# A change to a kernel

A Trainium2 kernel in raw Bass. Each change is traced through the code before it is run; then its result is given, and at the end why.

## The inputs

From the reference program:

~~~python
D_MODEL = 2048
BATCH = 1
SEQ = 256
DEPTH = 1
DEC_BATCH = 8
DEC_SEQ = 8
PAST_LEN = 2048
PAGE_SIZE = 128
HEAD_DIM = 128
CONV_WIDTH = (D_MODEL * 3) // 8
POOL_WIDTH = D_MODEL // 4
CHUNK_WIDTH = D_MODEL - CONV_WIDTH - POOL_WIDTH
CONV_K = 3
CHUNK = 128
N_CHUNK_HEADS = CHUNK_WIDTH // HEAD_DIM
POOL_WINDOWS = (2, 4, 8, 16)
N_POOL_GROUPS = len(POOL_WINDOWS)
POOL_GROUP_DIM = POOL_WIDTH // N_POOL_GROUPS
POOL_BUF = max(POOL_WINDOWS) - 1
IN_WIDTH = 3 * CONV_WIDTH + 2 * CHUNK_WIDTH + POOL_WIDTH
N_EXPERT_GROUPS = 4
EXPERTS_PER_GROUP = 4
N_EXPERTS = N_EXPERT_GROUPS * EXPERTS_PER_GROUP
TOP_K_EXPERT = 2
D_EXPERT = D_MODEL // 4
ALPHA = (2 * DEPTH) ** 0.25
BETA = (8 * DEPTH) ** -0.25
LN_EPS = 1e-5
kernel_name = "hybrid_conv_chunkmlp_pool_hmoe_step"
_drawn_inputs = setup_inputs
def setup_inputs(seed: int = 0) -> dict:
    key = jax.random.key(seed)
    ks = jax.random.split(key, 26)
    f = jnp.float32
    nrm = lambda k, s: jax.random.normal(k, s, f)
    return {
        "x_prompt": nrm(ks[0], (BATCH, SEQ, D_MODEL)),
        "x_sample": nrm(ks[1], (DEC_BATCH, DEC_SEQ, D_MODEL)),
        "state_conv": nrm(ks[2], (DEPTH, DEC_BATCH, CONV_K - 1, CONV_WIDTH)),
        "state_pool": nrm(ks[3], (DEPTH, DEC_BATCH, POOL_BUF, POOL_WIDTH)),
        "w_in": nrm(ks[4], (DEPTH, D_MODEL, IN_WIDTH)) * D_MODEL ** -0.5,
        "conv_w": nrm(ks[5], (DEPTH, CONV_K, CONV_WIDTH)) * CONV_K ** -0.5,
        "sgu_ln_g": 1.0 + 0.1 * nrm(ks[6], (DEPTH, CHUNK_WIDTH)),
        "sgu_ln_b": 0.01 * nrm(ks[7], (DEPTH, CHUNK_WIDTH)),
        "sgu_w": nrm(ks[8], (DEPTH, N_CHUNK_HEADS, CHUNK, CHUNK)) * CHUNK ** -0.5,
        "sgu_b": 1.0 + 0.1 * nrm(ks[9], (DEPTH, N_CHUNK_HEADS, CHUNK)),
        "pool_w": nrm(ks[10], (DEPTH, N_POOL_GROUPS, POOL_GROUP_DIM, POOL_GROUP_DIM)) * POOL_GROUP_DIM ** -0.5,
        "pool_scale": 1.0 + 0.1 * nrm(ks[11], (DEPTH, POOL_WIDTH)),
        "w_out": nrm(ks[12], (DEPTH, D_MODEL, D_MODEL)) * (D_MODEL ** -0.5 * BETA),
        "ln1_g": 1.0 + 0.1 * nrm(ks[13], (DEPTH, D_MODEL)),
        "ln1_b": 0.01 * nrm(ks[14], (DEPTH, D_MODEL)),
        "router_group_w": nrm(ks[15], (DEPTH, D_MODEL, N_EXPERT_GROUPS)) * D_MODEL ** -0.5,
        "router_group_b": 0.01 * nrm(ks[16], (DEPTH, N_EXPERT_GROUPS)),
        "router_expert_w": nrm(ks[17], (DEPTH, D_MODEL, N_EXPERTS)) * D_MODEL ** -0.5,
        "router_expert_b": 0.01 * nrm(ks[18], (DEPTH, N_EXPERTS)),
        "expert_w_gate": nrm(ks[19], (DEPTH, N_EXPERTS, D_MODEL, D_EXPERT)) * D_MODEL ** -0.5,
        "expert_w_up": nrm(ks[20], (DEPTH, N_EXPERTS, D_MODEL, D_EXPERT)) * D_MODEL ** -0.5,
        "expert_w_down": nrm(ks[21], (DEPTH, N_EXPERTS, D_EXPERT, D_MODEL)) * (D_EXPERT ** -0.5 * BETA),
        "ln2_g": 1.0 + 0.1 * nrm(ks[22], (DEPTH, D_MODEL)),
        "ln2_b": 0.01 * nrm(ks[23], (DEPTH, D_MODEL)),
    }
def setup_inputs(seed=0):
    import zlib
    import numpy as np
    out = dict(_drawn_inputs(seed))
    spreads = {}
    factors = {'sgu_ln_b': 5.804,
     'ln1_b': 3.563,
     'router_group_b': 8.0,
     'router_expert_b': 14.886,
     'ln2_b': 5.779}
    for name, (base, spread) in spreads.items():
        noise = np.random.default_rng([zlib.crc32(name.encode()), seed]).standard_normal(out[name].shape)
        drawn = base * np.exp(spread * noise) if base else spread * noise
        out[name] = __import__('jax').numpy.asarray(drawn.astype(out[name].dtype))
    for name, factor in factors.items():
        out[name] = (out[name] * factor).astype(out[name].dtype)
    return out
~~~

## The kernel

This version passes the check below. Parts that the changes do not touch are left out, as marked.

~~~python
import concourse.bass as bass
from concourse import mybir
FP32 = mybir.dt.float32
F32R = mybir.dt.float32r
INT32 = mybir.dt.int32
ALU = mybir.AluOpType
ACT = mybir.ActivationFunctionType
AXX = mybir.AxisListType.X
P = 128
ALPHA = 2 ** 0.25
EPS = 1e-5
class Tally:
    def __init__(self, sem):
        self.sem, self.value, self.base, self.per = sem, 0, 0, None
    def inc(self, instruction):
        instruction.then_inc(self.sem, 1)
        self.value = self.value + 1
        self.base += 1
        return self.value
    def enter(self, turn, per):
        self.start, self.per = self.base, per
        self.value = self.base + turn * per
    def leave(self, turns):
        assert self.base - self.start == self.per, (self.base - self.start, self.per)
        self.base = self.value = self.start + self.per * turns
def hybrid_trunk_kernel(nc, x_prompt, x_sample, state_conv, state_pool, w_in, conv_w, sgu_ln_g,
# ... lines 27 to 30 left out
    D = x_prompt.shape[2]
    SEQ = x_prompt.shape[1]
    NB, NT = x_sample.shape[0:2]
    NTOK = SEQ + NB * NT
    TILES = [(0, P), (P, P), (SEQ, NTOK - SEQ)]
    KT = D // P
    CONV = state_conv.shape[3]
    POOL = state_pool.shape[3]
    CHW = D - CONV - POOL
    CT, HT, PT = CONV // P, CHW // P, POOL // P
    PBUF = state_pool.shape[2]
    NG, NE = rg_w.shape[2], re_w.shape[2]
    EG = NE // NG
    F = w_gate.shape[3]
    FT = F // P
    GW = 2 * P
    CK = 8
    CH = CK * GW
    RING = 3
    G_P, G_V, G_U, G_H, G_C, G_B, G_O = 0, 2, 5, 8, 11, 14, 17
    G_END = G_O + D // GW
# ... lines 52 to 57 left out
    USE = {name: n for n, name in enumerate(uses)}
    USE_O = len(uses)
    C = 64
    HD = D // 2
    HK = KT // 2
    FH = F // 2
    PAIRS = 4
    UNITS = PAIRS + FT // 2
    SLOTS = 9
    FIRST = 11
    EARLY = 5
    RP = 32
    RQ = P // RP
    NR = NG + NE
    BIG = 4096.0
    KB = 1024
    base = (nc.sbuf_base + 63) // 64 * 64
    def at(name, offset, shape, dt=FP32):
        return nc.alloc_sbuf_tensor_at(name, shape, dt, offset=base + offset, align_bytes=4)
    RAW0 = 0
    RING_HI = RAW0 + 24 * KB
# ... lines 79 to 81 left out
    XA = T0 + 24 * KB
    XT_B = KT * NTOK * 4
    YT_HI0, YT_LO0 = XA + 2 * XT_B, XA + 3 * XT_B
    MISC = XA + 4 * XT_B + 6 * KB
# ... lines 86 to 91 left out
    aln_b = at("aln_b", RAW0 + 8 * KB, [P, D])
    xg = [at("xg0", MISC - 8 * KB, [P, D]), at("xg1", TOK0 + 16 * KB, [P, D])]
    w_hi = [at(f"w_hi{s}", RING_HI + s * 8 * KB, [P, CH], F32R) for s in range(RING)]
    w_lo = [at(f"w_lo{s}", RAW0 + s * 8 * KB, [P, CH], F32R) for s in range(RING)]
# ... lines 96 to 100 left out
    ROW = NTOK * 4
    ZW = 2 + SEQ + NB * (2 + NT)
    PW = PBUF + SEQ + NB * (PBUF + NT)
# ... lines 104 to 131 left out
    LATE = XA + 24 * KB
# ... lines 133 to 139 left out
    CO = MISC + PT * ROW
    ident = at("ident", CO, [P, P])
    before = at("before", CO + 512, [P, P])
    ones = at("ones", CO + 1024, [P, P])
    slots = at("slots", CO + 1536, [P, P])
    parT = at("parT", CO + 2048, [P, 3 * CT + PT])
    rcount = at("rcount", CO + 2144, [P, 16])
# ... lines 147 to 151 left out
    slots_i = at("slots_i", CO + 1536, [P, P], INT32)
    xstats = at("xstats", MISC, [P, 3, 8, 6])
    rg_nat = at("rg_nat", LATE + 7680, [P, KT, NG])
    re_nat = at("re_nat", LATE + 7936, [P, KT, NE])
    rw = at("rw", LATE + 8960, [P, KT, RP])
    rwb = at("rwb", LATE + 11008, [P, KT, NR])
    sums = at("sums", LATE + 12288, [P, 2, NR])
    rbias = at("rbias", LATE + 12544, [1, NR])
    zT = at("zT", YT_HI0, [P, KT, NTOK])
    beaten = at("beaten", YT_HI0 + 20 * KB, [P, 3 * (NG + 1), 4, 8])
    lgT = at("lgT", LATE + 13 * KB, [P, 3 * P])
    G0 = YT_HI0
    xT = at("xT", G0, [P, 2, PAIRS, 4, C])
    y_sb = at("y_sb", G0 + 8 * KB, [P, HD])
    group_slot = at("group_slot", G0 + 12 * KB, [P, 3, P])
    order = at("order", G0 + 13 * KB + 512, [P, EG, C])
    gated = at("gated", G0 + 15 * KB + 512, [P, EG, 2, C])
    gatedT = at("gatedT", G0 + 17 * KB + 512, [P, EG, P])
    a_sb = at("a_sb", G0 + 19 * KB + 512, [P, FH])
    aT = at("aT", G0 + 20 * KB + 512, [P, FT // 2, 2, C])
    last_aT = at("last_aT", G0 + 13 * KB + 512, [P, FT // 2, 2, C])
    last_y = at("last_y", G0, [P, HD])
    all_silu = at("all_silu", MISC - 16 * KB, [P, F])
    all_act = at("all_act", MISC - 14 * KB, [P, F])
    all_actT = at("all_actT", MISC - 12 * KB, [P, FT, P])
    small = [MISC + 576]
    def little(name, shape, dt=FP32):
        n = 4
        for d in shape[1:]:
            n *= d
        t = at(name, small[0], shape, dt)
        small[0] += n
        assert small[0] <= CO
        return t
    LG = NG + 1
    logits = little("logits", [P, 3, NR])
    offset = little("offset", [P, 3, NR])
    both = little("both", [P, 2, NR])
    fold = little("fold", [P, NR])
    FACTS = 3 + 2 * EG
    facts = little("facts", [P, 3, NG, FACTS])
    group_rank = little("group_rank", [P, 3, NG])
    told = little("told", [P, NG, FACTS])
    token_i = little("token_i", [P, 3], INT32)
    token = little("token", [P, 3])
    earlier = little("earlier", [P, 4, 4])
# ... lines 198 to 206 left out
    gb_nat = little("gb_nat", [P, 2, KT])
    gbT = little("gbT", [P, 2, 2, HK])
    norm_bias = little("norm_bias", [P, 3])
    count_max = little("count_max", [P, 1])
# ... lines 211 to 224 left out
    ps = nc.alloc_psum_tensor("ps", [P, 8, 512], FP32)
    S = nc.alloc_semaphore
# ... lines 227 to 266 left out
    gatedT_full, gatedT_ready = S("gatedT_full"), S("gatedT_ready")
    xT_full, xT_ready = S("xT_full"), S("xT_ready")
# ... lines 269 to 283 left out
    z_dram = nc.dram_tensor("z_rows", (NTOK, D), FP32).ap()
    def tb(n):
        return n % 2, n // 2 + 1
    def wait_read(eng, *names):
        for name in names:
            b, full = tb(USE[name])
            eng.wait_ge(tb_free[b], full)
    def wait_group_read(eng, g):
        eng.wait_ge(pair_free[g % 3], g // 3 + 1)
    win_v = w_in[0].rearrange("(p t) n -> p t n", t=KT)
    wout_v = w_out[0].rearrange("(j p) n -> p j n", p=P)
    COL_P, COL_V = 3 * CONV + 2 * CHW, 3 * CONV + CHW
    x_tiles = [x_prompt[0, 0:P, :], x_prompt[0, P:SEQ, :], x_sample.rearrange("b t d -> (b t) d")]
    HALF_O = (1, 0)
    def wait_alone(eng, sem, value, turns):
        eng.wait_ge(sem, value)
        eng.sem_inc(turns, 1)
    def small_inputs(sp):
# ... lines 302 to 310 left out
        for b in range(NB):
            sp.dma_start(wsb_nat[NT * b:NT * (b + 1), :, NT * b:NT * (b + 1)],
                          sgu_w[0][:, 0:NT, 0:NT].rearrange("h t s -> t h s")).then_inc(sgu_in, 16)
        sp.dma_start(sg_g[:, :], sgu_ln_g[0:1, :].to_broadcast([P, CHW])).then_inc(gb_in, 16)
        sp.dma_start(sg_b[:, :], sgu_ln_b[0:1, :].to_broadcast([P, CHW])).then_inc(gb_in, 16)
        sp.dma_start(new_pool_sample[0][:, 0:PBUF - NT, :], state_pool[0][:, NT:PBUF, :])\
           .then_inc(copy_out, 16)
# ... lines 318 to 320 left out
    ORDER = [(0, u) for u in range(PAIRS)]
# ... lines 322 to 324 left out
    AT = {unit: i for i, unit in enumerate(ORDER)}
    DMAS = [2 if u < PAIRS else 1 for e, u in ORDER]
    def slot(i):
        return i if i < FIRST else (i - FIRST) % SLOTS
    def all_in(i):
        return 16 * sum(DMAS[n] for n in range(i + 1) if slot(n) == slot(i))
    def units_used(i):
        return i - FIRST + 1 if i < FIRST + SLOTS else i - SLOTS + 1
    def load_half(sp, i, n):
        e, u = ORDER[i]
        s, h, c = slot(i), u // 2, 4 * (u % 2)
        src = (gate_v, up_v)[n]
        sp.dma_start(gu_w[s][:, n, :].rearrange("p (c f) -> p c f", c=4), src[:, e, h, c:c + 4, :])\
          .then_inc(unit_full[s], 16)
    def sp_program(sp):
        def load_x(i):
            m = TILES[i][1]
            sp.dma_start(tok[0:m, i, :], x_tiles[i]).then_inc(x_in[i], 16)
# ... lines 343 to 345 left out
        for c in range(2 * G_O):
# ... lines 347 to 352 left out
            sp.dma_start(raw[c % 3][:, :].rearrange("p (t n) -> p t n", t=CK),
                         win_v[:, CK * h:CK * h + CK, col:col + GW]).then_inc(raw_full[c % 3], 16)
            if c in (12, 16, 20, 24):
                load_half(sp, (c - 12) // 8, (c - 12) // 4 % 2)
        for o in range(16):
# ... lines 358 to 360 left out
            sp.dma_start(raw[c % 3][:, :].rearrange("p (t n) -> p t n", t=CK),
                         wout_v[:, CK * h:CK * h + CK, col:col + GW]).then_inc(raw_full[c % 3], 16)
            if 4 <= o < 10:
                if o == 4:
# ... lines 365 to 369 left out
    def pool_program(pool):
# ... lines 371 to 378 left out
        pool.affine_select(out=before[:, :], in_=ones[:, :], compare_op=ALU.is_gt, fill=0.0,
                           base=0, pattern=[[1, P]], channel_multiplier=-1).then_inc(pool_const, 1)
        pool.tensor_copy(slots[:, :], slots_i[:, :]).then_inc(pool_const, 1)
        pool.tensor_copy(rcount[:, :], rcount_i[:, :]).then_inc(pool_const, 1)
        pool.wait_ge(sgu_in, 16 * (1 + NB))
# ... lines 384 to 389 left out
    def group_products(pe, g, acts, halves, turn=0, turns_at=0, wait_half=None, between=None):
        hi, lo = acts
        pair = g % 3
        if g >= 3:
            pe.wait_ge(pair_free[pair], g // 3 + turn * (turns_at // 3))
        for n in range(2):
            if n and wait_half:
                pe.wait_ge(*wait_half)
            k = (2 * g + n) % 3
# ... lines 399 to 440 left out
    def pe_mixer(pe):
        def bank_of(n, add=0):
            b, full = tb(n)
            if n >= 2:
                pe.wait_ge(tb_free[b], full - 1 + add)
            return b, ps[:, TB0 + b, :]
# ... lines 447 to 457 left out
        X, Y = (xT_hi, xT_lo), (yT_hi, yT_lo)
# ... lines 459 to 461 left out
        b, bank = bank_of(USE["par"])
# ... lines 463 to 465 left out
        b, bank = bank_of(USE["spool"])
# ... lines 467 to 470 left out
        b, bank = bank_of(USE["sconv"])
# ... lines 472 to 481 left out
        b, bank = bank_of(USE["pout0"])
# ... lines 483 to 486 left out
        b, bank = bank_of(USE["pout1"])
# ... lines 488 to 497 left out
        b, bank = bank_of(USE["wsb"])
# ... lines 499 to 512 left out
        def mix_head(h):
            b, bank = bank_of(USE[f"mix{h}"])
            head = slice(P * h, P * (h + 1))
            for c in range(2):
                pe.matmul(bank[:, P * c:P * (c + 1)], vtok[:, c, head], wsT[:, h, :], start=True, stop=True)
            pe.matmul(bank[:, SEQ:NTOK], vtok[0:64, 2, head], wsbT[:, h, :], start=True, stop=True)\
              .then_inc(tb_full[b], 1)
        def heads_between(k):
            if k == 0:
                pe.wait_ge(vn_ready, 3)
            if k % 2 == 0 and k // 2 < HT:
                mix_head(k // 2)
# ... lines 525 to 560 left out
    def split_hi(act, c, turn=0, per=0):
        k = c % 3
        act.wait_ge(raw_full[k], 16 * (c // 3 + 1) + turn * (16 * per // 3))
        if c >= RING:
            act.wait_ge(w_used, c - RING + 1 + turn * per)
        act.activation(w_hi[k][:, :], raw[k][:, :], ACT.Copy).then_inc(hi_ready, 1)
    def split_lo(dve, c, turn=0, per=0):
        k = c % 3
        if c == 0:
            dve.wait_ge(first_half, 1)
        dve.wait_ge(hi_ready, c + 1 + turn * per)
        dve.tensor_tensor(w_lo[k][:, :], raw[k][:, :], w_hi[k][:, :].bitcast(FP32), ALU.subtract)\
           .then_inc(lo_ready, 1)
    def store_z(eng, k, cols):
        for n in (USE_O + 2 * (k - 1), USE_O + 2 * (k - 1) + 1):
            b, full = tb(n)
            eng.wait_ge(tb_free[b], full)
        for i, (t0, m) in enumerate(TILES):
            eng.dma_start(z_dram[t0:t0 + m, cols], tok[0:m, i, cols]).then_inc(z_stored, 16)
    def act_mixer(act):
        def copy_use(name, out, in_of):
            b, full = tb(USE[name])
            act.wait_ge(tb_full[b], full)
            act.activation(out, in_of(ps[:, TB0 + b, :]), ACT.Copy).then_inc(tb_free[b], 1)
        def copy_group(g, out):
            pair = g % 3
            act.wait_ge(w_used, 2 * g + 2)
            act.activation(out, ps[:, 2 * pair:2 * pair + 2, 0:NTOK], ACT.Copy)\
               .then_inc(pair_free[pair], 1)
        def y_hi(first, n):
            act.activation(yT_hi[:, first:first + n, :], tmp[:, 0:n, :], ACT.Copy).then_inc(yhi_ready, 1)
# ... lines 592 to 601 left out
        def sample_new(g2, width, hist):
            return g2.rearrange("p j (b t) -> p j b t", b=NB)[:, :, :, hist:hist + NT]
# ... lines 604 to 691 left out
        def copy_out_group(k, turn=0):
            g = G_O + k
            pair = g % 3
            act.wait_ge(w_used, 2 * g + 2 + 6 * turn)
            if k >= 3 or not isinstance(turn, int):
                b, full = tb(USE_O + 2 * k + 1)
                act.wait_ge(tb_full[b], full - 3 + 3 * turn)
            act.activation(mixT[k % 3][:, :, :], ps[:, 2 * pair:2 * pair + 2, 0:NTOK], ACT.Copy)\
               .then_inc(pair_free[pair], 1)
        with act.Fori(0, 2) as s:
            for i in range(3):
# ... lines 703 to 710 left out
    def dve_mixer(dve):
        steps = Tally(dve_step)
        def link(instruction):
            dve.wait_ge(dve_step, steps.inc(instruction))
        def y_lo(first, n, count):
            dve.wait_ge(yhi_ready, count)
            dve.tensor_tensor(yT_lo[:, first:first + n, :], tmp[:, 0:n, :],
                              yT_hi[:, first:first + n, :].bitcast(FP32), ALU.subtract)\
               .then_inc(ylo_ready, 1)
            dve.wait_ge(ylo_ready, count)
        def norm_scale():
            dve.tensor_scalar(vstd[:, :], vmv[:, :, 1], EPS, None, ALU.add).then_inc(var_ready, 1)
# ... lines 723 to 735 left out
        def samples(t, j, hist):
            return t[:, j, hist + SEQ:].rearrange("p (b t) -> p b t", b=NB)
        def new(t):
            return t[:, SEQ:NTOK].rearrange("p (b t) -> p b t", b=NB)
        for g in range(G_O + 2):
# ... lines 741 to 811 left out
            if g in (7, 8, 9):
# ... lines 813 to 817 left out
                dve.tensor_tensor(tmp[:, 0:2, :], ps[:, 2 * pair:2 * pair + 2, 0:NTOK],
                                  mixu[:, 2 * k:2 * k + 2, :], ALU.mult).then_inc(pair_free[pair], 1)
            if g == 12:
                dve.wait_ge(small_out, 16 * (2 + NB))
# ... lines 822 to 827 left out
            if g in (13, 14, 15):
# ... lines 829 to 834 left out
                for f in range(2):
# ... lines 836 to 838 left out
                    if f == 0:
                        link(last)
                last.then_inc(pair_free[pair], 1)
                wait_group_read(dve, g - 2)
                for j in (2 * k, 2 * k + 1):
# ... lines 844 to 859 left out
            for k in {16: (0,), 17: (1, 2)}.get(g, ()):
# ... lines 861 to 863 left out
                dve.tensor_tensor(tmp[:, 0:2, :], ps[:, 2 * pair:2 * pair + 2, 0:NTOK],
                                  convt[:, 2 * k:2 * k + 2, :], ALU.mult).then_inc(pair_free[pair], 1)
                y_lo(2 * k, 2, 5 + k)
        def residual(k, turn=0):
# ... lines 868 to 927 left out
    ACC, Y, GU, MS, COUNTS, INFO = 0, 4, 6, 7, 4, 5
    FILLS = 4
    SPREAD = {(3, 0): 0, (3, 1): 1, (3, 2): 2, (4, 0): 3, (4, 2): 4, (5, 0): 5, (5, 1): 6, (5, 2): 7}
    def where(e):
        return e // EG, e % EG
    def fill_bank(e, j):
        return j if e == 0 else MS
    def sp_experts(sp):
        sp.wait_ge(w_used, CHUNKS1)
        order = [EARLY, EARLY + 1, SLOTS, EARLY + 2, SLOTS + 1, SLOTS - 1] + list(range(FIRST, len(ORDER)))
# ... lines 938 to 956 left out
    def sp_finish(sp):
        sp.wait_ge(out_done, 32 * NG)
        sp.wait_ge(copy_out, 16)
        sp.wait_ge(small_out, 16 * (4 + NB))
    def pool_experts(pool):
# ... lines 962 to 973 left out
        pool.memset(lgT[:, NTOK:3 * P], 0.0).then_inc(lgT_pad, 1)
        pool.memset(xg[0][:, :], 0.0).then_inc(xg_zero, 1)
        pool.wait_ge(z_stored, 16 * 6)
        pool.wait_ge(zT_full, 12)
        def gather(g):
            pool.wait_ge(xg_zero, g % 2 + 1)
            pool.wait_ge(rows_ready, g + 1)
            pool.indirect_dma_start(
                out=xg[g % 2][:, :], out_offset=None, in_=z_dram,
                in_offset=bass.IndirectOffsetOnAxis(ap=row[g][:, 0:1], axis=0),
                bounds_check=NTOK - 1, oob_is_err=False).then_inc(gathered, 16)
        def scatter(g):
            pool.wait_ge(z_normed, g + 1)
            pool.indirect_dma_start(
                out=y_prompt[0], out_offset=bass.IndirectOffsetOnAxis(ap=row[g][:, 0:1], axis=0),
                in_=xg[g % 2][:, :], in_offset=None,
                bounds_check=SEQ - 1, oob_is_err=False).then_inc(out_done, 16)
            pool.indirect_dma_start(
                out=y_tiles[2], out_offset=bass.IndirectOffsetOnAxis(ap=sample_row[g][:, 0:1], axis=0),
                in_=xg[g % 2][:, :], in_offset=None,
                bounds_check=NTOK - SEQ - 1, oob_is_err=False).then_inc(out_done, 16)
        gather(0)
        pool.memset(xg[1][:, :], 0.0).then_inc(xg_zero, 1)
        gather(1)
        pool.wait_ge(ring_used, FIRST)
# ... lines 999 to 1005 left out
    def pe_router(pe):
# ... lines 1007 to 1021 left out
        out = ps[:, 4, 0:2 * NR]
        pe.matmul(out, ones[:, :], sums[:, :, :].rearrange("p k n -> p (k n)"), start=True, stop=False)
        pe.matmul(out[:, NR:2 * NR], ones[0:1, :], rbias[:, :], start=False, stop=True).then_inc(both_made, 1)
        pe.wait_ge(rw_ready, 4)
        pe.wait_ge(zT_ready, 12)
# ... lines 1027 to 1034 left out
        for i in range(3):
            last = pe.matmul(ps[:, 6, NR * i:NR * (i + 1)], lgT[:, P * i:P * (i + 1)], fold[:, :],
                             start=True, stop=True)
        last.then_inc(raw_made, 1)
        def places_of(bank, cols, done):
            out = ps[:, bank, 0:3 * NR].rearrange("p (i n) -> p i n", i=3)[:, :, cols]
            pe.matmul(out, before[:, :], member[:, :, cols], start=True, stop=False)
            pe.matmul(out[:, 1:3, :], ones[:, :], member[:, 0:2, cols], start=False, stop=False)
            pe.matmul(out[:, 2:3, :], ones[:, :], member[:, 0:1, cols], start=False, stop=True).then_inc(done, 1)
        pe.wait_ge(group_ready, 1)
        places_of(GU, slice(0, NG), rank_made)
# ... lines 1046 to 1050 left out
        pe.wait_ge(member_ready, 1)
        places_of(MS, slice(NG, NR), pos_made)
        for i, (t0, m) in enumerate(TILES):
            last = pe.matmul(ps[:, COUNTS, 0:NE], ones[0:m, :], member[0:m, i, NG:NR],
                             start=(i == 0), stop=(i == 2))
        last.then_inc(counted, 1)
    def pe_experts(pe):
        def info(g, n, done):
            for i, (t0, m) in enumerate(TILES):
                last = pe.matmul(ps[:, INFO, 0:n], group_slot[0:m, i, :], facts[0:m, i, g, 0:n],
                                 start=(i == 0), stop=(i == 2))
            last.then_inc(done, 1)
        def fill(pair, j):
            g, k = where(2 * pair)
            pe.wait_ge(xn_ready, 2 * g + j // 2 + 1)
            pe.wait_ge(order_ready, g + 1)
            if pair:
                pe.wait_ge(xT_ready, FILLS * pair + j)
                pe.wait_ge(gatedT_ready, pair // 2)
            for c in range(4):
                col = HD * (j // 2) + 4 * (j % 2) + c
                last = pe.matmul(ps[:, fill_bank(pair, j), P * c:P * (c + 1)],
                                 xg[g % 2][:, col:HD * (j // 2 + 1):HK],
                                 order[:, k:k + 2, :].rearrange("p k s -> p (k s)"), start=True, stop=True)
            last.then_inc(xT_full, 1)
        def spread(e, j):
            n = SPREAD[e, j]
            pe.wait_ge(y_ready, e - 1)
            pe.wait_ge(ln_spread, n) if n else pe.wait_ge(ln_lo_ready, 1)
            if (e, j) == (4, 2):
                pe.wait_ge(told_ready, 3)
            for q in range(2):
                r = 2 * n + q
                one = one_of[:, r:r + 1].to_broadcast([16, P])
                pe.matmul(ps[:, Y + q, :], one, ln_hi[:, :], start=True, stop=False)
                last = pe.matmul(ps[:, Y + q, :], one, ln_lo[:, :], start=False, stop=True)
            last.then_inc(ln_made, 1)
        def weights_back(g):
            pe.wait_ge(gated_ready, g + 1)
            pe.wait_ge(xT_ready, FILLS * (2 * g + 2))
            for k in range(EG):
                last = pe.transpose(ps[:, MS, P * k:P * (k + 1)],
                                    gated[:, k, :, :].rearrange("p h s -> p (h s)"), ident[:, :])
            last.then_inc(gatedT_full, 1)
        def combine(e):
            g, k = where(e)
            pe.wait_ge(y_ready, e + 1)
            y = last_y if e == NE - 1 else y_sb
            if k == 0:
                pe.wait_ge(gatedT_ready, g + 1)
                if g:
                    pe.wait_ge(acc_read, g)
            for q in range(2):
                if e == NE - 1 and q:
                    pe.wait_ge(y_ready, NE + 1)
                for h in range(2):
                    half = slice(C * h, C * (h + 1))
                    last = pe.matmul(ps[:, ACC + 2 * h + q, :], gatedT[half, k, :],
                                     y[half, 512 * q:512 * (q + 1)], start=(k == 0), stop=(k == EG - 1))
                if e == NE - 1 and q == 0:
                    last.then_inc(acc_half, 1)
            if k == EG - 1:
                last.then_inc(acc_full, 1)
        def last_rows(b):
            pe.wait_ge(rows_scaled, 1)
            pe.matmul(ps[:, ACC + b, :], ident[:, :], xg[(NG - 1) % 2][:, 512 * b:512 * (b + 1)],
                      start=False, stop=False)
        def gate_up(e, j):
            i = AT[e, j]
            pe.wait_ge(xT_ready, FILLS * (e // 2) + j + 1)
            if e and j == 0:
                pe.wait_ge(a_ready, e)
            pe.wait_ge(unit_full[slot(i)], all_in(i))
            w = gu_w[slot(i)][:, :, :].rearrange("p g (c f) -> p g c f", c=4)
            for c in range(4):
                x = xT[:, e % 2, j, c, :]
                for side in range(2):
                    last = pe.matmul(ps[C * side:C * (side + 1), GU, :], x,
                                     w[:, :, c, FH * side:FH * (side + 1)],
                                     start=(j == 0 and c == 0), stop=(j == PAIRS - 1 and c == 3))
            last.then_inc(ring_used, 1)
        def turn_a(e):
            pe.wait_ge(a_ready, e + 1)
            bank = Y
            if e == NE - 1:
                bank = MS
                pe.wait_ge(xT_ready, FILLS * NE // 2)
                pe.wait_ge(gatedT_ready, NG)
            elif e:
                pe.wait_ge(y_ready, e)
            if e + 1 in (3, 4, 5):
                pe.wait_ge(ln_spread, (3, 5, 8)[e - 2])
            for c in range(FT // 2):
                last = pe.transpose(ps[:, bank, P * c:P * (c + 1)], a_sb[:, c:FH:2], ident[:, :])
            last.then_inc(aT_full, 1)
        def down(e, between=None):
            pe.wait_ge(aT_ready, e + 1)
            pe.wait_ge(told_ready, min((e + 1) // EG + 2, NG))
            turned, out = (aT, Y) if e < NE - 1 else (last_aT, GU)
            for u in range(2):
                if u and between:
                    between()
                i = AT[e, PAIRS + u]
                pe.wait_ge(unit_full[slot(i)], all_in(i))
                for q in range(2):
                    for n in range(2):
                        f = 2 * u + n
                        for side in range(2):
                            col = HD * side + 512 * q
                            last = pe.matmul(ps[C * side:C * (side + 1), out + q, :], turned[:, f % 2, f // 2, :],
                                             down_w[slot(i)][:, n, col:col + 512],
                                             start=(f == 0), stop=(f == FT - 1))
                    if e == NE - 1 and u and q == 0:
                        last.then_inc(half_down, 1)
                last.then_inc(ring_used, 1)
        pe.wait_ge(group0_ready, 1)
        pe.wait_ge(rows_ready, 1)
        info(0, FACTS, info_made)
        fill(0, 0)
        for e in range(NE):
            g, k = where(e)
            for j in range(PAIRS):
                if e == 0 and j + 1 < FILLS:
                    fill(0, j + 1)
                gate_up(e, j)
                if e == NE - 1:
                    last_rows(j)
                if e % 2 and e + 1 < NE:
                    fill((e + 1) // 2, j)
                if k == 0 and j == 1 and g < NG - 1:
                    pe.wait_ge(group_slot_ready, g + 2)
                    pe.wait_ge(told_ready, g + 1)
                    if e:
                        pe.wait_ge(y_ready, e - 1)
                    if e == 4:
                        pe.wait_ge(ln_spread, 4)
                    info(g + 1, FACTS, info_made)
                if (e, j) in SPREAD:
                    spread(e, j)
            if e == 0:
                pe.wait_ge(facts_ready, 1)
                continue
            turn_a(e - 1)
            if e > 1:
                combine(e - 2)
            if k == 1:
                weights_back(g)
            if e < NE - 1:
                down(e - 1)
        down(NE - 2, lambda: turn_a(NE - 1))
        down(NE - 1)
        combine(NE - 2)
        combine(NE - 1)
    def act_router(act):
        def turn(n):
            i, q = divmod(n, 4)
            t0, m = TILES[i]
            act.wait_ge(zT_full, n + 1)
            act.copy(zT[:, 4 * q:4 * q + 4, t0:t0 + m],
                     ps[:, n % 8, :].rearrange("p (t c) -> p t c", t=4)[:, :, 0:m]).then_inc(zT_ready, 1)
        for n in range(3):
            turn(n)
        act.wait_ge(var_ready, 2)
        act.activation(vrstd[:, :], vstd[:, :], ACT.Sqrt).then_inc(std_ready, 1)
        for n in range(3, 12):
            turn(n)
        act.wait_ge(lgT_made, 1)
        act.copy(lgT[:, 0:NTOK], ps[:, 5, 0:NTOK]).then_inc(lgT_ready, 1)
        act.wait_ge(gexp_in, 1)
        act.activation(expd[:, :, :], expd[:, :, :], ACT.Exp).then_inc(gexp_out, 1)
    def act_experts(act):
        def evict_fill(pair, j):
            n = FILLS * pair + j + 1
            act.wait_ge(xT_full, n)
            for c in range(4):
                hc = 4 * (j % 2) + c
                last = act.activation(xT[:, :, j, c, :],
                                      ps[:, fill_bank(pair, j), P * c:P * (c + 1)].rearrange("p (k s) -> p k s", k=2),
                                      ACT.Identity, bias=gbT[:, 1, j // 2, hc:hc + 1],
                                      scale=gbT[:, 0, j // 2, hc:hc + 1])
            last.then_inc(xT_ready, 1)
        def turned_a(e):
            to, bank = (aT, Y) if e < NE - 1 else (last_aT, MS)
            act.wait_ge(aT_full, e + 1)
            act.copy(to[:, :, :, :].rearrange("p c h s -> p (c h s)"), ps[:, bank, 0:FH]).then_inc(aT_ready, 1)
        def results(e, turned):
            if e < NE - 1:
                turned_a(e)
            if turned:
                act.wait_ge(gatedT_full, turned)
                act.copy(gatedT[:, :, :].rearrange("p k s -> p (k s)"), ps[:, MS, :]).then_inc(gatedT_ready, 1)
            if e == NE - 2:
                turned_a(NE - 1)
            if e == NE - 1:
                act.wait_ge(half_down, 1)
                act.copy(last_y[:, 0:512], ps[:, GU, :]).then_inc(y_ready, 1)
            act.wait_ge(ring_used, AT[e, UNITS - 1] + 1)
            if e == NE - 1:
                act.copy(last_y[:, 512:HD], ps[:, MS, :]).then_inc(y_ready, 1)
            else:
                act.copy(y_sb[:, :].rearrange("p (b c) -> p b c", b=2), ps[:, Y:Y + 2, :]).then_inc(y_ready, 1)
        def root(g):
            act.wait_ge(z_var, g + 1)
            act.activation(zrstd[:, :], zrstd[:, :], ACT.Sqrt).then_inc(z_std, 1)
        def copy_spread(e, j):
            n = SPREAD[e, j]
            to, col = (aln_g, aln_b, lng, lnb)[n // 2], 1024 * (n % 2)
            act.wait_ge(ln_made, n + 1)
            act.activation(to[:, col:col + 1024].rearrange("p (b c) -> p b c", b=2), ps[:, Y:Y + 2, :], ACT.Copy,
                           scale=ALPHA if n < 4 else 1.0).then_inc(ln_spread, 1)
        act.activation(one_of[:, :], ident[0:16, 0:16], ACT.Copy).then_inc(one_of_ready, 1)
        for j in range(FILLS):
            evict_fill(0, j)
        for e in range(NE):
            g, k = where(e)
            for j in range(FILLS - 1):
                if e % 2 and e + 1 < NE:
                    evict_fill((e + 1) // 2, j)
                if (e, j) in SPREAD:
                    copy_spread(e, j)
            act.wait_ge(ring_used, AT[e, PAIRS - 1] + 1)
            if e:
                act.wait_ge(aT_full, e)
            act.activation(a_sb[:, :], ps[:, GU, 0:FH], ACT.Silu).then_inc(silu_ready, 1)
            if e % 2 and e + 1 < NE:
                evict_fill((e + 1) // 2, FILLS - 1)
            if e:
                results(e - 1, g + 1 if k == 1 else 0)
            if e == 2:
                act.wait_ge(ln_nat_in, 16 * 4)
                act.activation(ln_hi[:, :], ln_nat[:, :], ACT.Copy).then_inc(ln_hi_ready, 1)
            if k == 1 and g:
                root(g - 1)
        results(NE - 1, 0)
        act.activation(spare[:, :], vstd[:, 0:1], ACT.Sqrt)
        root(NG - 1)
    def dve_router(dve, steps, link):
        def tt(out, a, b, op):
            link(dve.tensor_tensor(out, a, b, op))
        def rows(g):
            dve.tensor_scalar(row[g][:, :], ps[:, INFO, 0:1], BIG, None, ALU.add).then_inc(rows_ready, 1)
            link(dve.tensor_scalar(in_prompt[:, :], ps[:, INFO, 0:1], SEQ - BIG, BIG, ALU.is_lt, ALU.mult))
            steps.inc(dve.scalar_tensor_tensor(out=sample_row[g][:, :], in0=ps[:, INFO, 0:1], scalar=BIG - SEQ,
                                               in1=in_prompt[:, :], op0=ALU.add, op1=ALU.add))
        for n, t in enumerate((vrstd, norm_bias)):
            steps.inc(dve.tensor_copy(facts[:, :, :, 1 + 2 * EG + n], t[:, :].unsqueeze(2).to_broadcast([P, 3, NG])))
        dve.wait_ge(both_made, 1)
        link(dve.tensor_copy(both[:, :, :].rearrange("p k n -> p (k n)"), ps[:, 4, 0:2 * NR]))
        ROWS = [P, 3, NR]
        tt(offset[:, :, :], both[:, 0:1, :].to_broadcast(ROWS), norm_bias[:, :].unsqueeze(2).to_broadcast(ROWS),
           ALU.mult)
        tt(offset[:, :, :], offset[:, :, :], both[:, 1:2, :].to_broadcast(ROWS), ALU.add)
        dve.wait_ge(raw_made, 1)
        tt(logits[:, :, :], ps[:, 6, 0:3 * NR].rearrange("p (i n) -> p i n", i=3),
           vrstd[:, :].unsqueeze(2).to_broadcast(ROWS), ALU.mult)
        tt(logits[:, :, :], logits[:, :, :], offset[:, :, :], ALU.add)
        group_of, mask = member[:, :, 0:NG], member[:, :, NG:NR]
        GROUPS = [P, 3, NG]
        dve.wait_ge(pool_const, 14)
        link(dve.tensor_reduce(gsum[:, :], logits[:, :, 0:NG], AXX, ALU.max))
        tt(is_most[:, :, :], logits[:, :, 0:NG], gsum[:, :].unsqueeze(2).to_broadcast(GROUPS), ALU.is_equal)
        B4 = [P, 3, NG, 4]
        tt(beaten[:, 0:3, :, 0:4], is_most[:, :, :].unsqueeze(2).to_broadcast(B4),
           earlier[:, :, :].unsqueeze(1).to_broadcast(B4), ALU.mult)
        link(dve.tensor_reduce(not_first[:, :, :], beaten[:, 0:3, :, 0:4], AXX, ALU.add))
        dve.scalar_tensor_tensor(out=group_of, in0=not_first[:, :, :], scalar=0.0, in1=is_most[:, :, :],
# ... lines 1317 to 1320 left out
        link(dve.tensor_reduce(most_of[:, :], rows4, AXX, ALU.max))
        dve.tensor_tensor(expd4, rows4, most_of[:, :].unsqueeze(2).to_broadcast([P, 3 * LG, 4]),
                          ALU.subtract).then_inc(gexp_in, 1)
        SH = [P, 3 * LG, 4, 4]
        others, own = rows4.unsqueeze(2).to_broadcast(SH), rows4.unsqueeze(3).to_broadcast(SH)
        steps.inc(dve.tensor_tensor(beaten[:, :, :, 0:4], others, own, ALU.is_gt))
        tt(beaten[:, :, :, 4:8], others, own, ALU.is_equal)
        dve.wait_ge(rank_made, 1)
        ranks = ps[:, GU, 0:3 * NR].rearrange("p (i n) -> p i n", i=3)
        link(dve.scalar_tensor_tensor(out=group_rank[:, :, :], in0=ranks[:, :, 0:NG], scalar=1.0,
                                      in1=group_of, op0=ALU.add, op1=ALU.mult))
        dve.tensor_tensor(group_slot[:, :, :], slots[:, :].unsqueeze(1).to_broadcast([P, 3, P]),
                          group_rank[:, :, 0:1].to_broadcast([P, 3, P]), ALU.is_equal)\
           .then_inc(group_slot_ready, 1)
        tt(beaten[:, :, :, 4:8], beaten[:, :, :, 4:8],
           earlier[:, :, :].unsqueeze(1).to_broadcast(SH), ALU.mult)
        link(dve.tensor_reduce(place_in[:, :, :].rearrange("p i (g j) -> p (i g) j", j=4),
                               beaten[:, :, :, :], AXX, ALU.add))
        def by(t):
            return t.rearrange("p i (g j) -> p i g j", g=NG)
        dve.wait_ge(first_made, 1)
        rows(0)
        link(dve.tensor_scalar(chosen[:, :, :], place_in[:, :, NG:NR], 2.0, None, ALU.is_lt))
        dve.tensor_tensor(by(mask), by(chosen[:, :, :]), group_of.unsqueeze(3).to_broadcast([P, 3, NG, EG]),
                          ALU.mult).then_inc(member_ready, 1)
        dve.wait_ge(member_ready, 1)
# ... lines 1347 to 1351 left out
        link(dve.reciprocal(esum[:, :], esum[:, :]))
        steps.inc(dve.tensor_tensor(facts[:, :, :, 1 + EG:1 + 2 * EG], by(expd[:, :, NG:NR]),
                                    esum[:, :].unsqueeze(2).unsqueeze(3).to_broadcast([P, 3, NG, EG]), ALU.mult))
        dve.wait_ge(pos_made, 1)
        pos = ps[:, MS, 0:3 * NR].rearrange("p (i n) -> p i n", i=3)
        dve.wait_ge(counted, 1)
        E4 = [P, 3, NG, EG]
        count = ps[:, COUNTS, 0:NE].unsqueeze(1).to_broadcast([P, 3, NE])
        steps.inc(dve.tensor_copy(ahead[:, :, :], pos[:, :, NG:NR]))
        steps.inc(dve.tensor_reduce(count_max[:, :], ps[:, COUNTS, 0:NE], AXX, ALU.max))
        dve.wait_ge(dve_step, steps.value)
        link(dve.tensor_tensor(rest[:, :, :], count, ahead[:, :, :], ALU.subtract))
        tt(by(ahead[:, :, :]), by(ahead[:, :, :]), group_rank[:, :, :].unsqueeze(3).to_broadcast(E4), ALU.subtract)
        link(dve.scalar_tensor_tensor(out=ahead[:, :, :], in0=ahead[:, :, :], scalar=1.0, in1=rest[:, :, :],
                                      op0=ALU.add, op1=ALU.subtract))
# ... lines 1367 to 1369 left out
        tt(ahead[:, :, :], rest[:, :, :], ahead[:, :, :], ALU.add)
        link(dve.tensor_scalar(facts[:, :, :, 1:1 + EG], by(ahead[:, :, :]), fits[:, 0:1], None, ALU.mult))
        dve.tensor_scalar(row_no[:, :], token[:, 0:1], BIG + 1.0, None, ALU.add).then_inc(group0_ready, 1)
        return rows
    def dve_experts(dve, steps, link, rows):
        def places(g):
            dve.tensor_tensor(group_slot[:, :, :], slots[:, :].unsqueeze(1).to_broadcast([P, 3, P]),
                              group_rank[:, :, g:g + 1].to_broadcast([P, 3, P]), ALU.is_equal)\
               .then_inc(group_slot_ready, 1)
        def learn(g):
            dve.wait_ge(info_made, g + 1)
            dve.tensor_copy(told[:, g, :], ps[:, INFO, 0:FACTS]).then_inc(told_ready, 1)
        def pick(g):
            dve.wait_ge(told_ready, g + 1)
            if g:
                dve.wait_ge(xT_full, FILLS * 2 * g)
                dve.wait_ge(gatedT_full, g)
            dve.scalar_tensor_tensor(out=order[:, :, :], in0=slots[:, 0:C].unsqueeze(1).to_broadcast([P, EG, C]),
                                     scalar=row_no[:, 0:1],
                                     in1=told[:, g, 1:1 + EG].unsqueeze(2).to_broadcast([P, EG, C]),
                                     op0=ALU.subtract, op1=ALU.is_equal).then_inc(order_ready, 1)
            dve.wait_ge(order_ready, g + 1)
            for h in range(2):
                last = dve.tensor_tensor(gated[:, :, h, :], order[:, :, :],
                                         told[:, g, 1 + EG:1 + 2 * EG].unsqueeze(2).to_broadcast([P, EG, C]),
                                         ALU.mult)
            last.then_inc(gated_ready, 1)
        def normalise(g):
            x = xg[g % 2]
            dve.wait_ge(gathered, 16 * g + 16)
            for h in range(2):
                half = slice(HD * h, HD * (h + 1))
                dve.tensor_scalar(x[:, half], x[:, half], told[:, g, 1 + 2 * EG:2 + 2 * EG],
                                  told[:, g, 2 + 2 * EG:3 + 2 * EG], ALU.mult, ALU.add).then_inc(xn_ready, 1)
        def residual_rows(g):
            x = xg[g % 2]
            if g == 0:
                dve.wait_ge(ln_spread, 4)
            dve.wait_ge(xT_full, FILLS * 2 * (g + 1))
            link(dve.tensor_tensor(x[:, :], x[:, :], aln_g[:, :], ALU.mult))
            if g < NG - 1:
                link(dve.tensor_tensor(x[:, :], x[:, :], aln_b[:, :], ALU.add))
            else:
                dve.tensor_tensor(x[:, :], x[:, :], aln_b[:, :], ALU.add).then_inc(rows_scaled, 1)
        def finish(g):
            x = xg[g % 2]
            z = x[:, :]
            if g == NG - 1:
                z = ps[:, ACC:ACC + 4, :].rearrange("p b c -> p (b c)")
                for q in range(2):
                    if q:
# ... lines 1421 to 1425 left out
            else:
                dve.wait_ge(acc_full, g + 1)
                for b in range(4):
                    col = slice(512 * b, 512 * (b + 1))
                    last = dve.tensor_tensor(x[:, col], x[:, col], ps[:, ACC + b, :], ALU.add)
                    if b == 3:
                        last.then_inc(acc_read, 1)
# ... lines 1433 to 1453 left out
        for e in range(NE):
            g, k = where(e)
            if k == 0 and g < NG - 1:
                dve.wait_ge(info_made, g + 2)
                rows(g + 1)
                learn(g + 1)
            if e == 3:
# ... lines 1461 to 1463 left out
                dve.tensor_tensor(ln_lo[:, :], ln_nat[:, :], ln_hi[:, :].bitcast(FP32), ALU.subtract)\
                   .then_inc(ln_lo_ready, 1)
            if e == EG:
                residual_rows(0)
            dve.wait_ge(silu_ready, e + 1)
            dve.tensor_tensor(a_sb[:, :], ps[:, GU, FH:F], a_sb[:, :], ALU.mult).then_inc(a_ready, 1)
            if k == 1 and g:
                finish(g - 1)
            if k == 1 and g < NG - 2:
                places(g + 2)
            if k == 2:
# ... lines 1475 to 1480 left out
    GLOADS = 2 * PAIRS + FT
    WSLOT = (0, 1, 2, 3, 4, 5)
    def overflow(eng, general, first=None):
        eng.wait_ge(facts_ready, 1)
        most = eng.value_load(fullest[0:1, 0:1], min_val=0, max_val=NTOK)
        if first:
            first(eng)
        with eng.If(most > C):
            general(eng)
# ... lines 1490 to 1567 left out
        def link(instruction):
            dve.wait_ge(all_step, steps.inc(instruction))
# ... lines 1570 to 1606 left out
        def _(sp):
            sp_program(sp)
            sp_experts(sp)
            overflow(sp, sp_general, sp_finish)
        @block.gpsimd
        def _(pool):
            pool_program(pool)
            pool_experts(pool)
        @block.scalar
        def _(act):
            act_mixer(act)
            act_router(act)
            act_experts(act)
            overflow(act, act_general)
        @block.tensor
        def _(pe):
            pe_mixer(pe)
            pe_router(pe)
            pe_experts(pe)
            overflow(pe, pe_general)
        @block.vector
        def _(dve):
            steps, link = dve_mixer(dve)
            rows = dve_router(dve, steps, link)
            dve_experts(dve, steps, link, rows)
            overflow(dve, dve_general)
_INS = ["x_prompt", "x_sample", "state_conv", "state_pool", "w_in", "conv_w", "sgu_ln_g", "sgu_ln_b",
# ... lines 1634 to 1636 left out
def kernel(**inputs):
# ... lines 1638 to 1643 left out
    for name in _INS:
        a = np.ascontiguousarray(inputs[name])
        arrays[f"in_{name}"] = a
        args.append(nc.dram_tensor(f"in_{name}", a.shape, mb.dt.from_np(a.dtype),
# ... lines 1648 to 1655 left out
    for i, shape in enumerate(outs):
        args.append(nc.dram_tensor(f"out_{i}", shape, mb.dt.float32, kind="ExternalOutput").ap())
# ... lines 1658 to 1661 left out
~~~

## The check

Each version is built for the chip and then run in the instruction-level simulator with its race detector on. The run must end, and the outputs must be finite and agree with the reference within bounds. A version can fail by a data race, a semaphore race, a deadlock, NaN or inf, wrong values, a read of memory that it has not written, or a refusal by the build. The simulator fills memory that was never written with NaN and refuses most reads of bytes that still belong to an earlier tile.

## Change 1, to the kernel above

~~~diff
--- before.py
+++ after.py
@@ -161,10 +161,10 @@
     beaten = at("beaten", YT_HI0 + 20 * KB, [P, 3 * (NG + 1), 4, 8])
     lgT = at("lgT", LATE + 13 * KB, [P, 3 * P])
     G0 = YT_HI0
-    xT = at("xT", G0, [P, 2, PAIRS, 4, C])
+    xT = [at(f"xT{s}", G0 + s * 4 * KB, [P, PAIRS, 4, C]) for s in range(2)]
     y_sb = at("y_sb", G0 + 8 * KB, [P, HD])
     group_slot = at("group_slot", G0 + 12 * KB, [P, 3, P])
-    order = at("order", G0 + 13 * KB + 512, [P, EG, C])
+    order = at("order", G0 + 13 * KB + 512, [P, EG, P])
     gated = at("gated", G0 + 15 * KB + 512, [P, EG, 2, C])
     gatedT = at("gatedT", G0 + 17 * KB + 512, [P, EG, P])
     a_sb = at("a_sb", G0 + 19 * KB + 512, [P, FH])
@@ -1060,18 +1060,18 @@
                 last = pe.matmul(ps[:, INFO, 0:n], group_slot[0:m, i, :], facts[0:m, i, g, 0:n],
                                  start=(i == 0), stop=(i == 2))
             last.then_inc(done, 1)
-        def fill(pair, j):
-            g, k = where(2 * pair)
+        def fill(e, j):
+            g, k = where(e)
             pe.wait_ge(xn_ready, 2 * g + j // 2 + 1)
             pe.wait_ge(order_ready, g + 1)
-            if pair:
-                pe.wait_ge(xT_ready, FILLS * pair + j)
-                pe.wait_ge(gatedT_ready, pair // 2)
+            if e:
+                if (e, j) != (1, 0):
+                    pe.wait_ge(xT_ready, FILLS * e + j)
+                pe.wait_ge(gatedT_ready, (e + 1) // EG)
             for c in range(4):
                 col = HD * (j // 2) + 4 * (j % 2) + c
-                last = pe.matmul(ps[:, fill_bank(pair, j), P * c:P * (c + 1)],
-                                 xg[g % 2][:, col:HD * (j // 2 + 1):HK],
-                                 order[:, k:k + 2, :].rearrange("p k s -> p (k s)"), start=True, stop=True)
+                last = pe.transpose(ps[:, fill_bank(e, j), P * c:P * (c + 1)],
+                                    xg[g % 2][:, col:HD * (j // 2 + 1):HK], order[:, k, :])
             last.then_inc(xT_full, 1)
         def spread(e, j):
             n = SPREAD[e, j]
@@ -1087,7 +1087,7 @@
             last.then_inc(ln_made, 1)
         def weights_back(g):
             pe.wait_ge(gated_ready, g + 1)
-            pe.wait_ge(xT_ready, FILLS * (2 * g + 2))
+            pe.wait_ge(xT_ready, FILLS * (EG * g + 3))
             for k in range(EG):
                 last = pe.transpose(ps[:, MS, P * k:P * (k + 1)],
                                     gated[:, k, :, :].rearrange("p h s -> p (h s)"), ident[:, :])
@@ -1117,13 +1117,13 @@
                       start=False, stop=False)
         def gate_up(e, j):
             i = AT[e, j]
-            pe.wait_ge(xT_ready, FILLS * (e // 2) + j + 1)
+            pe.wait_ge(xT_ready, FILLS * e + j + 1)
             if e and j == 0:
                 pe.wait_ge(a_ready, e)
             pe.wait_ge(unit_full[slot(i)], all_in(i))
             w = gu_w[slot(i)][:, :, :].rearrange("p g (c f) -> p g c f", c=4)
             for c in range(4):
-                x = xT[:, e % 2, j, c, :]
+                x = xT[e % 2][:, j, c, :]
                 for side in range(2):
                     last = pe.matmul(ps[C * side:C * (side + 1), GU, :], x,
                                      w[:, :, c, FH * side:FH * (side + 1)],
@@ -1134,7 +1134,7 @@
             bank = Y
             if e == NE - 1:
                 bank = MS
-                pe.wait_ge(xT_ready, FILLS * NE // 2)
+                pe.wait_ge(xT_ready, FILLS * NE)
                 pe.wait_ge(gatedT_ready, NG)
             elif e:
                 pe.wait_ge(y_ready, e)
@@ -1167,16 +1167,18 @@
         pe.wait_ge(rows_ready, 1)
         info(0, FACTS, info_made)
         fill(0, 0)
+        fill(0, 1)
         for e in range(NE):
             g, k = where(e)
             for j in range(PAIRS):
-                if e == 0 and j + 1 < FILLS:
-                    fill(0, j + 1)
+                if (e, j) == (0, 1):
+                    fill(0, 2)
+                    fill(0, 3)
                 gate_up(e, j)
                 if e == NE - 1:
                     last_rows(j)
-                if e % 2 and e + 1 < NE:
-                    fill((e + 1) // 2, j)
+                if e + 1 < NE:
+                    fill(e + 1, j)
                 if k == 0 and j == 1 and g < NG - 1:
                     pe.wait_ge(group_slot_ready, g + 2)
                     pe.wait_ge(told_ready, g + 1)
@@ -1198,8 +1200,7 @@
             if e < NE - 1:
                 down(e - 1)
         down(NE - 2, lambda: turn_a(NE - 1))
-        down(NE - 1)
-        combine(NE - 2)
+        down(NE - 1, lambda: combine(NE - 2))
         combine(NE - 1)
     def act_router(act):
         def turn(n):
@@ -1219,13 +1220,12 @@
         act.wait_ge(gexp_in, 1)
         act.activation(expd[:, :, :], expd[:, :, :], ACT.Exp).then_inc(gexp_out, 1)
     def act_experts(act):
-        def evict_fill(pair, j):
-            n = FILLS * pair + j + 1
+        def evict_fill(e, j):
+            n = FILLS * e + j + 1
             act.wait_ge(xT_full, n)
             for c in range(4):
                 hc = 4 * (j % 2) + c
-                last = act.activation(xT[:, :, j, c, :],
-                                      ps[:, fill_bank(pair, j), P * c:P * (c + 1)].rearrange("p (k s) -> p k s", k=2),
+                last = act.activation(xT[e % 2][:, j, c, :], ps[:, fill_bank(e, j), P * c:P * c + C],
                                       ACT.Identity, bias=gbT[:, 1, j // 2, hc:hc + 1],
                                       scale=gbT[:, 0, j // 2, hc:hc + 1])
             last.then_inc(xT_ready, 1)
@@ -1263,17 +1263,17 @@
             evict_fill(0, j)
         for e in range(NE):
             g, k = where(e)
-            for j in range(FILLS - 1):
-                if e % 2 and e + 1 < NE:
-                    evict_fill((e + 1) // 2, j)
-                if (e, j) in SPREAD:
-                    copy_spread(e, j)
+            if e + 1 < NE:
+                for j in range(FILLS - 1):
+                    evict_fill(e + 1, j)
+                    if (e, j) in SPREAD:
+                        copy_spread(e, j)
             act.wait_ge(ring_used, AT[e, PAIRS - 1] + 1)
             if e:
                 act.wait_ge(aT_full, e)
             act.activation(a_sb[:, :], ps[:, GU, 0:FH], ACT.Silu).then_inc(silu_ready, 1)
-            if e % 2 and e + 1 < NE:
-                evict_fill((e + 1) // 2, FILLS - 1)
+            if e + 1 < NE:
+                evict_fill(e + 1, FILLS - 1)
             if e:
                 results(e - 1, g + 1 if k == 1 else 0)
             if e == 2:
@@ -1382,15 +1382,15 @@
         def pick(g):
             dve.wait_ge(told_ready, g + 1)
             if g:
-                dve.wait_ge(xT_full, FILLS * 2 * g)
+                dve.wait_ge(xT_full, FILLS * EG * g)
                 dve.wait_ge(gatedT_full, g)
-            dve.scalar_tensor_tensor(out=order[:, :, :], in0=slots[:, 0:C].unsqueeze(1).to_broadcast([P, EG, C]),
+            dve.scalar_tensor_tensor(out=order[:, :, :], in0=slots[:, :].unsqueeze(1).to_broadcast([P, EG, P]),
                                      scalar=row_no[:, 0:1],
-                                     in1=told[:, g, 1:1 + EG].unsqueeze(2).to_broadcast([P, EG, C]),
+                                     in1=told[:, g, 1:1 + EG].unsqueeze(2).to_broadcast([P, EG, P]),
                                      op0=ALU.subtract, op1=ALU.is_equal).then_inc(order_ready, 1)
             dve.wait_ge(order_ready, g + 1)
             for h in range(2):
-                last = dve.tensor_tensor(gated[:, :, h, :], order[:, :, :],
+                last = dve.tensor_tensor(gated[:, :, h, :], order[:, :, 0:C],
                                          told[:, g, 1 + EG:1 + 2 * EG].unsqueeze(2).to_broadcast([P, EG, C]),
                                          ALU.mult)
             last.then_inc(gated_ready, 1)
@@ -1405,7 +1405,7 @@
             x = xg[g % 2]
             if g == 0:
                 dve.wait_ge(ln_spread, 4)
-            dve.wait_ge(xT_full, FILLS * 2 * (g + 1))
+            dve.wait_ge(xT_full, FILLS * EG * (g + 1))
             link(dve.tensor_tensor(x[:, :], x[:, :], aln_g[:, :], ALU.mult))
             if g < NG - 1:
                 link(dve.tensor_tensor(x[:, :], x[:, :], aln_b[:, :], ALU.add))
~~~

### Trace

1. Hunks in order.
   - Buffers: `xT` becomes two [P,4,4,64] tensors at G0 and G0+4 KB. `order` grows from [P,4,64] to [P,4,128].
   - `fill(e, j)`: one fill per expert instead of one per pair. It uses a transpose with `order[:, k, :]`, new `xT_ready` and `gatedT_ready` waits, and an exemption for (1,0).
   - `weights_back`, `gate_up`, `turn_a`: new `xT_ready` thresholds.
   - PE loop: `fill(0,0)` and `fill(0,1)` go up front, `fill(0,2)` and `fill(0,3)` at (0,1), and `fill(e+1,j)` after every `gate_up` with `e + 1 < NE`.
   - Tail: `combine(NE-2)` moves inside `down(NE-1)`.
   - ACT: `evict_fill(e, j)` waits `xT_full` at 4e+j+1 and runs for every expert.
   - DVE: `pick` and `residual_rows` thresholds become 16g and 16(g+1), and `pick` writes 128 columns.

2. Space. `xT[0]` covers G0 to 4 KB and `xT[1]` 4 to 8 KB, the same 8192 bytes as before. `order` takes 4·128·4 = 2048 bytes, from 13.5 KB to 15.5 KB, where `gated` begins. `group_slot` ends at 12 KB + 1536 = 13.5 KB. Nothing overlaps. `last_aT` lies over `order`: it is written after `aT_full` 16, and `turn_a(15)` waits `xT_ready` 64, so every fill has finished reading `order`. `last_y` lies over `xT[0]`, which expert 14 reads last. Closed.

3. The transpose operand. The input slice runs from `HD*(j//2)+4*(j%2)+c` in steps of 8, which gives 128 columns, and the output is 128 fp32 columns of one bank. Is `order[:, k, :]` a legal stand-in for an identity? The Trainium skill (TensorE: Matmul & The Clock Gate) gives a transpose as in.T @ identity. `rest = count - ahead` suggests that rows outside the expert are placed after its members, which would make a full 128-wide permutation. Some of those lines are left out, so this is not proven. `evict_fill` takes only columns P*c to P*c+64, the 64 slots of the expert. Nothing printed refutes it.

4. Banks. `fill_bank(0,j)` is 0, 1, 2, 3; later experts use bank 7. `fill(1,0)` writes bank 7, which held `pos`. DVE copied `pos` before `group0_ready`, with a wait on `dve_step` between, and PE waits `group0_ready`. So the first write of bank 7 is ordered without an `xT_ready` wait. Closed for bank 7.

5. PE order for expert 0. Two lines decide it: `if (e, j) == (0, 1): fill(0, 2); fill(0, 3)` sits before `gate_up`, and `fill(e + 1, j)` comes after it. By hand, with the `xT_full` value each fill leaves:
   - `fill(0,0)`, bank 0: 1
   - `fill(0,1)`, bank 1: 2
   - j=0: `gate_up(0,0)`, then `fill(1,0)`, bank 7: 3
   - j=1: `fill(0,2)`, bank 2: 4
   - `fill(0,3)`, bank 3: 5
   - `gate_up(0,1)`, then `fill(1,1)`, bank 7: 6

   So `fill(1,0)` is third in program order.

6. ACT for the same trips: `n = FILLS * e + j + 1` and `act.wait_ge(xT_full, n)`.
   - `evict_fill(0,0)` waits 1 and reads bank 0, which is right.
   - `evict_fill(0,1)` waits 2 and reads bank 1, which is right.
   - `evict_fill(0,2)` waits 3 and reads bank 2. The third increment is from `fill(1,0)`, so bank 2 may not yet hold the fill.
   - `evict_fill(0,3)` waits 4 and reads bank 3, while the fourth increment belongs to `fill(0,2)`.
   - `evict_fill(1,0)` waits 5, which does cover `fill(1,0)`. From (1,1) at 6 the counts agree again.

7. Does some other wait order the read of bank 2 after its write? ACT has nothing but `xT_full` before these activations. Is the write held until after the read? `fill(0,2)` waits `xn_ready` 2 and `order_ready` 1, both from DVE; `if e:` is false, so it waits no `xT_ready`. The preceding `gate_up(0,0)` waits `xT_ready` 1 only, and `fill(1,0)` skips its `xT_ready` wait by the exemption. The next PE wait, in `gate_up(0,1)`, is `xT_ready` 2 and comes after the two fills. Neither direction is ordered. PE completing matmuls in order does not help, because the awaited increment belongs to the earlier instruction. This is a PE write against an ACT read of bank 2, and likewise of bank 3. The Trainium skill (PSUM — Partial Sum Buffer) calls a simultaneous TensorE write and ScalarE read in one bank and quadrant a collision.

8. Would it show as never-written memory instead? Banks 2 and 3 were written earlier: the router's z transposes use `ps[:, n % 8, :]` for n up to 11, and the mixer groups use low banks. The early read finds stale finite data, so there is no unwritten read.

9. Is there a hang before it? `xT_full` 3 and 4 come without waiting for ACT's later evicts. `fill(1,1)` waits `xT_ready` 5, supplied by `evict_fill(1,0)` once `fill(0,3)` brings the count to 5. `gate_up(0,3)` waits 4. No cycle starts here.

10. Later thresholds. `weights_back(0)` at e=1 waits `xT_ready` 12, after the fills of expert 2. `fill(3,*)` waits `gatedT_ready` 1, which ACT gives in `results(0,1)` during e=1. Group 1 waits 28 at e=5, after the fills of expert 6. `fill(15,*)` waits `gatedT_ready` 4, set during e=13. `pick(1)` waits `xT_full` 16, reached by `fill(3,3)` in e=2; the call site is left out. All reachable.

11. Tail. `combine(14)` in `down(15)` waits `y_ready` 15, which ACT raises from `down(14)`'s `ring_used`, not from `down(15)`. It writes ACC banks 0 to 3, while `down(15)` accumulates in banks 6 and 7. No cycle, no shared bank.

12. Weighing. The fault in steps 5 to 7 lies on the fixed PE and ACT orders: two evictions wait on a count that another fill reaches. The missing order exists on every schedule, and wrong numbers would be only its consequence. The forecast is a data race on PSUM banks 2 and 3 during expert 0's fills.

Verdict before the run: it fails with a data race (chance of passing: 4 in 100).

### Result

The version failed with a data race.

~~~text
PsumBankConflict: PSUM bank conflict (core 0): Activation READ(ps) and the earlier PE WRITE(ps) both use PSUM bank 2, partitions 0-31, and nothing orders them: the earlier instruction is PE instruction #2681 and engine Activation is only synchronized with PE instructions through #2677.
Prior Instruction I-3605 :  PE Matmult out=[dt.float32@ps_set+1408:[[4096, 128], [1, 128]]] in=[dt.float32@order_150_set:[[512, 128], [1, 128]], dt.float32@xg0_76_set+1027:[[2048, 128], [8, 128]]] start_tensor_calc=True stop_tensor_calc=True is_transpose=True tile_size=(128, 128) tile_position=(0, 0)  update:S[xT_full]++1
Current Instruction I-1090 : ACT Activation wait:S[xT_full]>=3 out=[dt.float32@xT0_146_set+512:[[1024, 128], [1, 64]]] in=[dt.float32@ps_set+1024:[[4096, 128], [1, 64]], dt.float32@gbT_180_set+24:[[32, 128], [1, 1]], dt.float32@gbT_180_set+8:[[32, 128], [1, 1]], 0] func=ActivationFunctionType.Identity 
~~~

## Trying a fix

Step 6 found it: Activation's `xT_full>=3` wait in `evict_fill(0,2)` covers PE only through #2677, in `fill(1,0)`, whereas #2681, in `fill(0,2)`, writes bank 2. Counts 4 and 5 are needed; `n` supplies them without changing the PE order the change chose.

~~~diff
--- before.py
+++ after.py
@@ -1222,5 +1222,5 @@
     def act_experts(act):
         def evict_fill(e, j):
-            n = FILLS * e + j + 1
+            n = FILLS * e + j + 1 + (e == 0 and j > 1)
             act.wait_ge(xT_full, n)
             for c in range(4):
~~~

`evict_fill(0,2)` and `evict_fill(0,3)` now wait for 4 and 5, their own fills; `evict_fill(1,0)` keeps 5, which covers its fill at 3. Those two fills need no `xT_ready`, so no cycle arises, and `xT_ready` keeps its order. The other `xT_full` thresholds are whole experts and stand. The remaining risk is whether the left-out lines make `order` a full permutation and call `pick` in time. Chance of passing: 89 in 100.

The patched version passed the check.

The pass bears out that waits for counts 4 and 5 cover the fills of banks 2 and 3; the patched version was not run on a chip. The patch cures the fault: ACT now waits for the writes that it reads. It gives up no part of the change. The order of fills in the PE loop is another place to mend.

## Why change 1 failed

The deciding rule comes from the code: a wait on a count is met by whichever instruction increments, so the value names a producer only while the order of increments is known. The earlier kernel put fills of the next pair only under `if e % 2`, so the fills of pair 0 counted 1 to 4 in order.

A run on a chip could go wrong too, depending on timing: the Trainium skill's PSUM page says overlapping engine accesses to one bank and quadrant raise a collision and return wrong data, and an early read without overlap would take stale values (not run).

The trace in hindsight. The forecast was right. Steps 5 and 6 decided it by setting the increment order beside ACT's waits. Step 3 left the full-permutation question open because lines are left out; the patched version keeps the transpose with `order` and passes, which shows that the operand gives right outputs in the simulator on this check's inputs, though not that it is a full permutation. The same pass supports the thresholds and tail of steps 10 and 11, including `pick`, whose call site is left out. Bank 3, named in step 6, was not reached by the message; the patched version waits for its fill as well.

To carry over. When a change interleaves or reorders producers on one counting semaphore, write the increment order from the producer's loop beside each consumer's wait value, and check that each count is reached no earlier than the increment of the producer of the data being read.
